# A change to a kernel

A Trainium2 kernel in raw Bass. Each change is traced through the code before it is run; then its result is given, and at the end why.

## The inputs

From the reference program:

~~~python
D_MODEL = 1024
BATCH = 1
SEQ = 512
DEPTH = 1
D_MIX = D_MODEL
D_ATT = D_MIX // 2
D_HYENA = D_MIX - D_ATT
DIFF_HEAD_DIM = 64
V_HEAD_DIM = 2 * DIFF_HEAD_DIM
N_DIFF_HEADS = D_ATT // V_HEAD_DIM
N_HYENA_GROUPS = 8
HYENA_GROUP_DIM = D_HYENA // N_HYENA_GROUPS
D_IN = 3 * D_ATT + 3 * D_HYENA
HYENA_SHORT_CONV = 3
HYENA_EMB_DIM = 33
HYENA_FILTER_ORDER = 64
HYENA_DECAY_TARGET = 1e-2
HYENA_FAST_DECAY = 0.3
HYENA_SLOW_DECAY = 1.5
D_FF = 2816
REL_BUCKETS = 32
REL_MAX_DIST = 128
Q_BLOCK = 128
RMS_EPS = 1e-6
kernel_name = "hymba_diffattn_hyena_macaron_encoder"
F32 = jnp.float32
_drawn_inputs = setup_inputs
def setup_inputs(seed: int = 0) -> dict:
    key = jax.random.key(seed)
    ks = iter(jax.random.split(key, 48))
    def nrm(shape, scale):
        return jax.random.normal(next(ks), shape, F32) * scale
    def gain(shape):
        return 1.0 + nrm(shape, 0.02)
    D, L, FO, E = D_MODEL, DEPTH, HYENA_FILTER_ORDER, HYENA_EMB_DIM
    return {
        "x": nrm((BATCH, SEQ, D), 1.0),
        "rel_bias": nrm((REL_BUCKETS, N_DIFF_HEADS), 0.2),
        "ffn1_norm": gain((L, D)),
        "ffn1_w_gate": nrm((L, D, D_FF), D ** -0.5),
        "ffn1_w_up": nrm((L, D, D_FF), D ** -0.5),
        "ffn1_w_down": nrm((L, D_FF, D), D_FF ** -0.5),
        "mix_norm": gain((L, D)),
        "w_in": nrm((L, D, D_IN), D ** -0.5),
        "lambda_q1": nrm((L, DIFF_HEAD_DIM), 0.1),
        "lambda_k1": nrm((L, DIFF_HEAD_DIM), 0.1),
        "lambda_q2": nrm((L, DIFF_HEAD_DIM), 0.1),
        "lambda_k2": nrm((L, DIFF_HEAD_DIM), 0.1),
        "diff_subln": gain((L, V_HEAD_DIM)),
        "hy_conv_w": nrm((L, HYENA_SHORT_CONV, 3 * D_HYENA), HYENA_SHORT_CONV ** -0.5),
        "hy_conv_b": nrm((L, 3 * D_HYENA), 0.02),
        "hy_f_w1": nrm((L, E, FO), E ** -0.5),
        "hy_f_b1": nrm((L, FO), 0.02),
        "hy_f_w2": nrm((L, FO, FO), FO ** -0.5),
        "hy_f_b2": nrm((L, FO), 0.02),
        "hy_f_w3": nrm((L, FO, FO), FO ** -0.5),
        "hy_f_b3": nrm((L, FO), 0.02),
        "hy_f_w4": nrm((L, FO, 2 * D_HYENA), FO ** -0.5),
        "hy_f_freq": gain((L, FO)),
        "hy_bias": nrm((L, D_HYENA), 1.0),
        "hy_out_norm": gain((L, D_HYENA)),
        "w_out": nrm((L, D_MIX, D), D_MIX ** -0.5),
        "ffn2_norm": gain((L, D)),
        "ffn2_w_gate": nrm((L, D, D_FF), D ** -0.5),
        "ffn2_w_up": nrm((L, D, D_FF), D ** -0.5),
        "ffn2_w_down": nrm((L, D_FF, D), D_FF ** -0.5),
        "final_norm": gain((D,)),
    }
def setup_inputs(seed=0):
    import zlib
    import numpy as np
    out = dict(_drawn_inputs(seed))
    spreads = {}
    factors = {'ffn1_norm': 4.617,
     'lambda_k1': 8.0,
     'lambda_q2': 8.0,
     'diff_subln': 7.276,
     'hy_conv_b': 2.856,
     'hy_f_b1': 3.487,
     'hy_f_b2': 3.319,
     'hy_f_b3': 2.706,
     'hy_f_freq': 5.004,
     'hy_out_norm': 5.692,
     'ffn2_norm': 8.0,
     'final_norm': 2.777}
    for name, (base, spread) in spreads.items():
        noise = np.random.default_rng([zlib.crc32(name.encode()), seed]).standard_normal(out[name].shape)
        drawn = base * np.exp(spread * noise) if base else spread * noise
        out[name] = __import__('jax').numpy.asarray(drawn.astype(out[name].dtype))
    for name, factor in factors.items():
        out[name] = (out[name] * factor).astype(out[name].dtype)
    return out
~~~

## The kernel

This version passes the check below. Parts that the changes do not touch are left out, as marked.

~~~python
from contextlib import ExitStack
import math
import numpy as np
import concourse.bass as bass
from concourse import mybir
F32 = mybir.dt.float32
F32R = mybir.dt.float32r
ALU = mybir.AluOpType
ACT = mybir.ActivationFunctionType
AX = mybir.AxisListType
P = 128
D = 1024
S = 512
FF = 2816
KD = D // P
NF = FF // P
NT = S // P
HEADS = 4
DK = 64
NG = 4
# ... lines 21 to 34 left out
N_MIX = N_DOWN1 + 3 * KD
N_OUT = N_MIX + 6 * HEADS
N_FF2 = N_OUT + KD
N_DOWN2 = N_FF2 + 2 * NF
N_END = N_DOWN2 + 3 * KD
assert all(n % RAW == 0 for n in (N_DOWN1, N_MIX, N_OUT, N_FF2, N_DOWN2, N_END))
X_BANKS = (4, 5, 6, 1, 3, 7, 4, 5)
KEPT_BY_ACT = 2
WARM = 10
# ... lines 44 to 58 stand in the diff
for _name, _n in (("ffn1_norm", KD), ("mix_norm", KD), ("ffn2_norm", KD), ("final_norm", KD),
                  ("conv_w", 36), ("conv_b", 12), ("hy_out_norm", NG),
                  ("subln", 1)):
# ... lines 62 to 67 left out
def build(nc, a, out):
    ctx = ExitStack()
    with ctx:
# ... lines 71 to 89 left out
        ident, _ = place("ident", [P, P])
# ... lines 91 to 93 left out
        eps, _ = place("eps", [P, 1])
# ... lines 95 to 98 left out
        mix_r, _ = place("mix_r", [P, 48])
# ... lines 100 to 123 left out
        bias, bias_at = place("bias", [P, 2, bias_w])
        q_t, q_t_at = place("q_t", [P, S])
        k_t, k_t_at = place("k_t", [P, S])
        v_t, _ = place("v_t", [P, S])
        v_nat, _ = place("v_nat", [P, NT, P])
# ... lines 129 to 156 left out
        squares_h, _ = place("squares_h", [P, NG, S], at=hdiff_at)
# ... lines 158 to 174 left out
        bank = [ctx.enter_context(nc.psum_tensor(f"bank{i}", [P, S], F32)) for i in range(8)]
# ... lines 176 to 190 left out
        x_turned, resid_set, resid_sq, ssq_added, x_hi_made, x_split = (
            sem(n) for n in ("x_turned", "resid_set", "resid_sq", "ssq_added", "x_hi_made", "x_split"))
# ... lines 193 to 202 left out
        proj_read, score_sum, logit_set, prob_set, attn_set, r0_set = (
            sem(n) for n in ("proj_read", "score_sum", "logit_set", "prob_set", "attn_set", "r0_set"))
        v_turned, v_set, attn_turned, attn_t_set, pv_sum, att_sq, att_o_set = (
            sem(n) for n in ("v_turned", "v_set", "attn_turned", "attn_t_set", "pv_sum", "att_sq", "att_o_set"))
# ... lines 207 to 210 left out
        ends_zero, long_odd, long_sum, long_half, long_read, hy_o_set = (
            sem(n) for n in ("ends_zero", "long_odd", "long_sum", "long_half", "long_read", "hy_o_set"))
        hy_sq, hy_col_sum, hy_root, hy_inv, hy_wide, hy_spread, hy_scaled, mh_hi_made, mh_split = (
            sem(n) for n in ("hy_sq", "hy_col_sum", "hy_root", "hy_inv", "hy_wide", "hy_spread", "hy_scaled",
                             "mh_hi_made", "mh_split"))
        att_col_sum, att_mean, att_root, att_inv, att_spread, att_scaled, ma_hi_made, ma_split, out_sum = (
            sem(n) for n in ("att_col_sum", "att_mean", "att_root", "att_inv", "att_spread", "att_scaled",
# ... lines 218 to 220 left out
        dve_chain = sem("dve_chain")
        def wait(eng, s, count):
            if not (isinstance(count, int) and count <= 0):
                eng.wait_ge(s, count)
        def number(n0, stride=0, i=0):
# ... lines 226 to 230 left out
        GAIN = ["ffn1_norm", "mix_norm", "ffn2_norm", "final_norm"]
# ... lines 232 to 235 left out
        def _(sp):
            def load(src, kb, n0, stride=0, i=0):
                slot = n0 % RAW
                wait(sp, w_split, number(n0 - RAW + 1, stride, i))
                dst = raw[:, slot, 0:kb, :]
                if src.shape[1] != kb:
                    dst = dst.rearrange("p (k j) c -> p k (j c)", j=2)
                sp.dma_start(dst, src).then_inc(raw_landed[slot], 16)
            def others():
                sp.dma_start(z_t[:], a["c_z"]).then_inc(mlp_landed, 16)
                with nc.allow_non_contiguous_dma(reason="columns of constants"):
                    for k, name in enumerate(("hy_f_b1", "hy_f_b2", "hy_f_b3", "hy_f_freq")):
                        sp.dma_start(mlp_c[:, k:k + 1], a[name].rearrange("o f -> f o")).then_inc(mlp_landed, 16)
                    for name, key in (("mix_norm", "mix_norm"), ("ffn2_norm", "ffn2_norm"),
                                      ("conv_b", "hy_conv_b"), ("hy_out_norm", "hy_out_norm"),
                                      ("subln", "diff_subln")):
                        src = a[key].rearrange("o (k p) -> p (o k)", p=P)
                        sp.dma_start(cols[:, COLS[name]:COLS[name] + src.shape[1]], src).then_inc(cols_landed, 16)
# ... lines 254 to 268 left out
            def mlp_weights():
                sp.wait_ge(lam_dot, 2)
                for dst, name in ((w1, "hy_f_w1"), (w2, "hy_f_w2"), (w3, "hy_f_w3")):
                    sp.dma_start(dst[:], a[name][0]).then_inc(mlp_landed, 16)
# ... lines 273 to 314 left out
            for n, (part, pair) in enumerate(OUT_TILES):
                load(w[:, 4 * part:4 * part + 4, 2 * pair * P:2 * (pair + 1) * P], KD, N_OUT + n)
                if n == 1:
                    sp.wait_ge(resid_saved, 16)
                    sp.wait_ge(long_sum, NG)
# ... lines 320 to 330 left out
        def _(pool):
            nc.gpsimd.memset(ones[:], 1.0).then_inc(consts_set, 1)
            nc.gpsimd.memset(eps[:], EPS).then_inc(consts_set, 1)
# ... lines 334 to 338 left out
            def squares(s):
                wait(pool, ssq_summed, s - 1)
# ... lines 341 to 352 left out
            pool.wait_ge(w_used, N_MIX)
            nc.gpsimd.memset(zpad[:], 0.0).then_inc(pads_set, 1)
            for h in range(HEADS):
                wait(pool, logit_set, 2 * NT * (h - 1))
                toeplitz = bass.AP(vec_dram.tensor, vec_dram.offset + h * 2 * S, [[1, P], [1, bias_w]])
                pool.dma_start(bias[:, h % 2, :], toeplitz).then_inc(bias_landed[h % 2], 16)
# ... lines 359 to 361 left out
        def _(act):
            act.dma_start(ident[:], a["c_ident"]).then_inc(ident_landed, 16)
            act.dma_start(gain_rows[:], a["ffn1_norm"].rearrange("o (k p) -> (o k) p", p=P)).then_inc(gain_landed, 16)
            def split(kb, n0, stride=0, i=0):
                slot, half = n0 % RAW, n0 % SPLIT
                act.wait_ge(raw_landed[slot], number(16 * (n0 // RAW + 1), 16 * stride // RAW, i))
                wait(act, w_used, number(n0 - SPLIT + 1, stride, i))
                nc.scalar.copy(w_hi[:, half, 0:kb, :], raw[:, slot, 0:kb, :]).then_inc(w_hi_made, 1)
            def resid_block(s, j, stride=0, i=0):
                at = number(j, stride, i)
                act.wait_ge(resid_set, number(KD * (s - 1) + j + 1, stride, i))
                act.wait_ge(ssq_added, number((KD + 1) * (s - 1) + j + 1, stride, i))
                nc.scalar.activation(sq[:, j % 2, :], resid[:, at, :], ACT.Square).then_inc(resid_sq, 1)
                if s < 3:
                    nc.scalar.activation(x_hi[:, at, :], resid[:, at, :], ACT.Copy,
                                         scale=cols[:, bass.ds(at + COLS[GAIN[s]], 1)]).then_inc(x_hi_made, 1)
            def root(s):
                act.wait_ge(ssq_summed, s)
                nc.scalar.activation(x_r[:, 4:8], bank[7][:, 0:NT], ACT.Sqrt, bias=eps[:], scale=1.0 / D).then_inc(root_made, 1)
# ... lines 381 to 383 left out
            def gate_up(ffn, n_first, i, first=False):
                for b in range(2):
# ... lines 386 to 401 left out
                    wait(act, h_made, number(f0 - 1, 2, i))
# ... lines 403 to 406 left out
                    nc.scalar.copy(h_hi[:, number(b, 2, i), :], bank[2 + b][:]).then_inc(h_hi_made, 1)
# ... lines 408 to 415 left out
            def x_high(j):
                act.wait_ge(x_turned, j + 1)
                nc.scalar.activation(x_hi[:, j, :], bank[X_BANKS[j]][:], ACT.Copy,
                                     scale=col("ffn1_norm", j)).then_inc(x_hi_made, 1)
            def x_keep(j):
                act.wait_ge(x_split, j + 1)
                nc.scalar.copy(resid[:, j, :], bank[X_BANKS[j]][:]).then_inc(x_kept_act, 1)
            def x_squares(t0, t1):
                for t in range(t0, t1):
                    wait(act, x_sq, t)
                    nc.scalar.activation(sq[:].rearrange("p b s -> p (b s)"), x_nat[:, t, :], ACT.Square,
                                         accum_out=x_r[:, t:t + 1]).then_inc(x_sq, 1)
            def x_roots():
                act.wait_ge(x_sq, NT)
                nc.scalar.activation(x_r[:, 4:8], x_r[:, 0:4], ACT.Sqrt, bias=eps[:], scale=1.0 / D).then_inc(x_root, 1)
# ... lines 431 to 451 left out
            act.wait_ge(w_used, N_MIX)
# ... lines 453 to 457 left out
            def exps(h, qb):
                for c in range(2):
                    n = 2 * (NT * h + qb) + c
                    act.wait_ge(logit_set, n + 1)
                    wait(act, attn_set, NT * h + qb)
                    at = 16 + 2 * (NT * h + qb) + c
                    nc.scalar.activation(prob[:, c, :], logit[:, c, :], ACT.Exp, bias=stat[:, c:c + 1],
                                         scale=-1.0, accum_out=stat[:, at:at + 1]).then_inc(prob_set, 1)
            def tap(n):
                m, g = SEQ[n]
                act.wait_ge(proj_read, n + 1)
                if m > 3:
                    wait(act, vx_set, g)
                dst = x0c[:, g, :] if m == 3 else conv[:, m - 4, :]
                nc.scalar.activation(dst, zpad[:, m - 3, 1:S + 1], ACT.Identity, bias=col("conv_b", 4 * (m - 3) + g),
                                     scale=col("conv_w", 12 + 4 * (m - 3) + g)).then_inc(tap_set, 1)
            def kernel_even(k):
                act.wait_ge(kern_sum, k + 1)
                nc.scalar.copy(ksig[:, k, :], bank[4 + 2 * (k % 2)][:]).then_inc(kern_even, 1)
            def turned_values(g):
                act.wait_ge(vx_turned, g + 1)
                nc.scalar.copy(vx_nat[:, :, g * P:(g + 1) * P],
                               bank[4 + g][:].rearrange("p (t c) -> p t c", t=NT)).then_inc(vx_nat_set, 1)
            def qk_high(h, m):
                hi, src = ((q_hi, q_t), (k_hi, k_t))[m]
                act.wait_ge(proj_read, TILE_OF[m, h] + 1)
# ... lines 484 to 490 stand in the diff
                    act.wait_ge(attn_turned, NT * h + kt + 1)
                    nc.scalar.copy(attn_t[:, kt, :], bank[4 + kt % 2][:]).then_inc(attn_t_set, 1)
            def attended(h):
                act.wait_ge(pv_sum, h + 1)
                nc.scalar.activation(attn_t[:, 0, :], bank[6][:], ACT.Square).then_inc(att_sq, 1)
                nc.scalar.copy(att_o[:, h, :], bank[6][:]).then_inc(att_o_set, 1)
            def forward_even(f):
                if f:
                    act.wait_ge(dft_sum, 8)
                for k in range(2):
                    act.wait_ge(dft_sum, 4 * f + 2 * k + 1)
                    nc.scalar.copy((sig0, sig1)[f][:, 2 * k, :], bank[FORWARD_BANKS[2 * k]][:]).then_inc(spec_even, 1)
            def long_sines(g):
                if g == 0:
                    act.wait_ge(ends_zero, 1)
                act.wait_ge(long_odd, g + 1)
                wait(act, long_read, g - 1)
                nc.scalar.copy(conv[:, g % 2, 1:FQ + 1], bank[6][:, 0:FQ]).then_inc(long_half, 1)
# ... lines 509 to 526 stand in the diff
            def hy_high(g):
                act.wait_ge(hy_scaled, g + 1)
                nc.scalar.activation(mh_hi[:, g, :], hy_o[:, g, :], ACT.Copy, scale=col("hy_out_norm", g)).then_inc(mh_hi_made, 1)
            def att_high(h):
                act.wait_ge(att_scaled, h + 1)
                nc.scalar.activation(ma_hi[:, h, :].rearrange("p (t q) -> p t q", t=NT), back_to_front(att_o[:, h, :]),
                                     ACT.Copy, scale=col("subln")).then_inc(ma_hi_made, 1)
            split(8, N_MIX + 1)
# ... lines 535 to 584 left out
            split(8, N_MIX + 21)
            tap(19)
            exps(2, 2)
            split(8, N_MIX + 22)
            exps(2, 3)
            qk_high(3, 0)
            attn_turns(2, (0, 1))
            split(8, N_MIX + 23)
            qk_high(3, 1)
            attn_turns(2, (2, 3))
# ... lines 595 to 628 stand in the diff
            att_high(2)
            split(8, N_OUT + 3)
            att_roots(1)
            split(8, N_OUT + 4)
            att_high(3)
            for n in range(4, KD):
                split(8, N_OUT + n + 1)
                resid_block(2, 2 * (n - 4))
                resid_block(2, 2 * (n - 4) + 1)
            gate_up(1, N_FF2, 0, first=True)
# ... lines 639 to 643 left out
            nc.scalar.activation(rcol[:, 0:NT], bank[7][:, 0:NT], ACT.Sqrt, bias=eps[:], scale=1.0 / D).then_inc(col_root, 1)
            act.wait_ge(rcol_set, 1)
            for t in range(NT):
                act.wait_ge(fin_turned, 2 * t + 1)
                nc.scalar.activation(o_nat[:, t, 0:4 * P], bank[2 * t][:], ACT.Copy, scale=rcol[:, 4 + t:5 + t]).then_inc(out_even, 1)
        @block.vector
        def _(dve):
# ... lines 651 to 655 left out
            def split(kb, n0, stride=0, i=0):
                slot, half = n0 % RAW, n0 % SPLIT
                dve.wait_ge(w_hi_made, number(n0 + 1, stride, i))
                nc.vector.tensor_tensor(w_lo[:, half, 0:kb, :], raw[:, slot, 0:kb, :],
                                        w_hi[:, half, 0:kb, :].bitcast(F32), ALU.subtract).then_inc(w_split, 1)
            def resid_add(s, j, stride=0, i=0):
                at = number(j, stride, i)
                per = PER_BLOCK[s]
                if s == 2:
                    if j % 2 == 0:
                        dve.wait_ge(out_sum, j // 2 + 1)
                    else:
                        dve.wait_ge(w_used, N_OUT + OUT_TILES.index((0, j // 2)) + 1)
                    dve.wait_ge(resid_back, 16)
                    acc = bank[OUT_BANKS[j // 2][j % 2]][:]
                else:
                    dve.wait_ge(w_used, number(N_STAGE[s] + per * (j + 1), per * stride, i))
# ... lines 673 to 678 left out
            def x_low(j):
                dve.wait_ge(x_hi_made, j + 1)
                nc.vector.scalar_tensor_tensor(x_lo[:, j, :], bank[X_BANKS[j]][:], col("ffn1_norm", j),
                                               x_hi[:, j, :].bitcast(F32), ALU.mult, ALU.subtract).then_inc(x_split, 1)
            def x_inverse():
                dve.wait_ge(x_root, 1)
                nc.vector.reciprocal(x_r[:, 8:12], x_r[:, 4:8]).then_inc(x_inv, 1)
# ... lines 686 to 689 left out
            def resid_split(s, j, stride=0, i=0):
                at = number(j, stride, i)
                dve.wait_ge(x_hi_made, number(KD * s + j + 1, stride, i))
                nc.vector.scalar_tensor_tensor(x_lo[:, at, :], resid[:, at, :], cols[:, bass.ds(at + COLS[GAIN[s]], 1)],
                                               x_hi[:, at, :].bitcast(F32), ALU.mult, ALU.subtract).then_inc(x_split, 1)
            def invert(s):
                dve.wait_ge(root_made, s)
                nc.vector.reciprocal(x_r[:, 8:12], x_r[:, 4:8]).then_inc(tok_inv, 1)
# ... lines 698 to 798 left out
            def project(n):
                m, g = SEQ[n]
                dve.wait_ge(w_used, N_MIX + n + 1)
                src, r = bank[n % 2][:], rinv[:]
                dst = (q_t, k_t, v_t)[m][:] if m < 3 else zpad[:, m - 3, 1:S + 1]
                if m == 0:
                    src, r = (x.rearrange("p (t q) -> p t q", t=NT) for x in (src, r))
                    dst = back_to_front(dst)
                nc.vector.tensor_tensor(dst, src, r, ALU.mult).then_inc(proj_read, 1)
            def split_qk(h, m):
                dve.wait_ge(qk_hi_made, 2 * h + m + 1)
                lo, src, hi = ((q_lo, q_t, q_hi), (k_lo, k_t, k_hi))[m]
                nc.vector.tensor_tensor(lo[:], src[:], hi[:].bitcast(F32), ALU.subtract).then_inc(qk_split, 1)
            def filters(t):
# ... lines 813 to 815 left out
                wait(dve, filt_set, 2 * t)
# ... lines 817 to 825 left out
            def taps(n):
                m, g = SEQ[n]
                dst = x0c[:, g, :] if m == 3 else conv[:, m - 4, :]
                dve.wait_ge(tap_set, TAPPED.index(n) + 1)
                link(nc.vector.scalar_tensor_tensor(dst, zpad[:, m - 3, 0:S], col("conv_w", 4 * (m - 3) + g), dst, ALU.mult, ALU.add))
                link(nc.vector.scalar_tensor_tensor(dst, zpad[:, m - 3, 2:S + 2], col("conv_w", 24 + 4 * (m - 3) + g), dst,
                                                    ALU.mult, ALU.add))
                if m == 5:
                    link(nc.vector.tensor_tensor(zpad[:, 2, 1:S + 1], conv[:, 0, :], conv[:, 1, :], ALU.mult))
                    z = zpad[:, 2, :]
                    back_from = lambda at: bass.AP(z.tensor, z.offset + at, [z.ap[0], [-1, FQ]])
                    nc.vector.tensor_tensor(vx[:, g, 0:FQ], z[:, 1 + FQ:1 + S], back_from(1 + FQ), ALU.add)
                    nc.vector.tensor_tensor(vx[:, g, FQ:S], back_from(1 + S), z[:, 1:1 + FQ], ALU.subtract).then_inc(vx_set, 1)
            def logits(h, qb):
                if qb == 0:
                    dve.wait_ge(bias_landed[h % 2], 16 * (h // 2 + 1))
                for c in range(2):
                    n = 2 * (NT * h + qb) + c
                    dve.wait_ge(score_sum, n + 1)
                    wait(dve, prob_set, n - 1)
# ... lines 846 to 848 left out
            def combine(h, qb):
# ... lines 850 to 858 left out
                if qb == NT - 1:
                    sums = stat[:, 16 + 2 * NT * h:16 + 2 * NT * (h + 1)].rearrange("p (t c) -> p t c", c=2)
                    nc.vector.reciprocal(stat[:, 48 + NT * h:48 + NT * (h + 1)], sums[:, :, 0]).then_inc(r0_set, 1)
            def kernel_spectrum(k):
# ... lines 863 to 865 left out
                dst = kern_p if k < 2 else kern_q
# ... lines 867 to 871 left out
                nc.vector.tensor_tensor(dst[:, 2 + f, :], x, y, ALU.subtract).then_inc(kern_set, 1)
# ... lines 873 to 925 left out
            def long_read_out(g):
                dve.wait_ge(long_half, g + 1)
                dve.wait_ge(long_sum, g + 1)
                b, c, o = bank[INV_BANKS[g]][:], conv[:, g % 2, :], hy_o[:, g, :]
                def pick(ap, at, *dims):
                    return bass.AP(ap.tensor, ap.offset + at, [ap.ap[0], *dims])
                nc.vector.tensor_tensor(pick(o, FQ, [2, P], [1, 2]), pick(b, 0, [1, P], [P + 1, 2]), pick(c, 0, [1, P], [P + 1, 2]),
                                        ALU.add)
                nc.vector.tensor_tensor(pick(o, FQ - 1, [-2, P], [-1, 2]), pick(b, P + 1, [1, P], [-P, 2]),
                                        pick(c, P + 1, [1, P], [-P, 2]), ALU.subtract).then_inc(long_read, 1)
# ... lines 936 to 945 stand in the diff
            def hy_low(g):
                dve.wait_ge(mh_hi_made, g + 1)
                nc.vector.scalar_tensor_tensor(mh_lo[:, g, :], hy_o[:, g, :], col("hy_out_norm", g), mh_hi[:, g, :].bitcast(F32),
                                               ALU.mult, ALU.subtract).then_inc(mh_split, 1)
            def att_means(h):
                dve.wait_ge(att_col_sum, h + 1)
                dve.wait_ge(r0_set, h + 1)
                mean, r0 = stat[:, 64 + NT * h:64 + NT * (h + 1)], stat[:, 48 + NT * h:48 + NT * (h + 1)]
# ... lines 954 to 960 stand in the diff
                nc.vector.tensor_tensor(inv, inv, stat[:, 48 + NT * h0:48 + NT * h1], ALU.mult).then_inc(att_inv, 1)
            def att_scale(h):
                dve.wait_ge(att_spread, h + 1)
# ... lines 964 to 1067 left out
            split(8, N_MIX + 22)
# ... lines 1069 to 1071 left out
            split(8, N_MIX + 23)
            logits(3, 0)
            combine(3, 0)
            project(22)
# ... lines 1076 to 1104 stand in the diff
            att_inverse(0)
            for h in range(3):
                att_scale(h)
            split(8, N_OUT + 2)
# ... lines 1109 to 1111 left out
            split(8, N_OUT + 3)
# ... lines 1113 to 1126 left out
            down(3, 1, last=True)
            dve.wait_ge(col_root, 1)
            nc.vector.reciprocal(rcol[:, 4:8], rcol[:, 0:4]).then_inc(rcol_set, 1)
            dve.wait_ge(rcol_set, 1)
            for t in range(NT):
                dve.wait_ge(fin_turned, 2 * t + 2)
# ... lines 1133 to 1139 stand in the diff
                for k, (hi, lo) in enumerate(operand):
                    if ready:
                        pe.wait_ge(ready[0], ready[1] + k + 1)
# ... lines 1143 to 1150 stand in the diff
            def sum_squares(s):
                pe.wait_ge(ssq_added, (KD + 1) * s + 1)
                for t in range(NT):
                    ins = nc.tensor.matmul(bank[7][:, t:t + 1], ssq[:, t * P:(t + 1) * P], ones[:, 0:1], start=True, stop=True)
                ins.then_inc(ssq_summed, 1)
            def spread_tokens(s):
                pe.wait_ge(tok_inv, s)
                for t in range(NT):
                    ins = nc.tensor.matmul(bank[7][:, t * P:(t + 1) * P], x_r[:, 8 + t:9 + t].to_broadcast([P, P]), ident[:],
                                           start=True, stop=True)
                ins.then_inc(tok_spread, 1)
            def gate_up(ffn, n_first, i, first=False):
                for b in range(2):
                    f0 = NF * ffn + b
                    n = n_first + 2 * b
                    if first and ffn == 0:
# ... lines 1167 to 1173 stand in the diff
                    wait(pe, h_split, number(f0 - 1, 2, i))
                    tile(bank[b][:], x_ops, n, 4, i, ready=(x_split, 16 * ffn) if first and b == 0 else None)
# ... lines 1176 to 1182 stand in the diff
                        mlp((4 * i + j) // 2)
                    wait(pe, resid_set, number(KD * (s - 1) + j - 1, 4, i))
                    for c, (k0, kb) in enumerate(CHUNKS):
                        tile(bank[4 + j % 2][:], h_ops[k0:k0 + kb], N_STAGE[s] + 3 * j + c, 12, i,
                             first=c == 0, last=c == 2,
                             ready=(h_split, NF * (s // 2) + k0) if first and j == 0 else None)
            def mlp(k):
                src = (z_t, act3, act3)[k][:]
                if k == 0:
                    pe.wait_ge(mlp_landed, 16 * 8)
                wait(pe, mlp_act, k)
                nc.tensor.matmul(bank[6][0:FO, :], (w1, w2, w3)[k][:], src, start=True, stop=True).then_inc(mlp_sum, 1)
            def x_turn(k):
                pe.wait_ge(x_landed[k], 16)
                for j in (2 * k, 2 * k + 1):
                    if j >= 6:
                        pe.wait_ge(x_kept_act, j - 5)
                        pe.wait_ge(x_split, j - 5)
# ... lines 1201 to 1203 left out
            def x_part(n, ks):
                for k in ks:
                    pe.wait_ge(x_split, k + 1)
# ... lines 1207 to 1212 left out
            def x_spreads():
# ... lines 1214 to 1224 left out
            nc.tensor.transpose(bank[2][:, 0:KD], gain_rows[:], ident[0:KD, 0:KD]).then_inc(gain_turned, 1)
# ... lines 1226 to 1236 left out
            for i in range(4):
                gate_up(0, N_FF1, i, first=i == 0)
            pe.wait_ge(late_landed, 32)
            for k in range(2):
                nc.tensor.matmul(bank[4 + k][0:HEADS, :], rel[:], onehot[:, k * S:(k + 1) * S],
                                 start=True, stop=True).then_inc(vec_sum, 1)
            with pe.Fori(4, NF // 2) as i:
                gate_up(0, N_FF1, i)
# ... lines 1245 to 1253 stand in the diff
                    part, block = slice(DK * c, DK * (c + 1)), slice(qb * P, (qb + 1) * P)
                    nc.tensor.matmul(bank[2 + c][:], q_hi[part, block], k_hi[part, :], start=True, stop=False)
                    nc.tensor.matmul(bank[2 + c][:], q_hi[part, block], k_lo[part, :], start=False, stop=False)
                    nc.tensor.matmul(bank[2 + c][:], q_lo[part, block], k_hi[part, :], start=False,
# ... lines 1258 to 1261 left out
            def filters(t):
                if t == 1:
                    pe.wait_ge(root_made, 1)
                wait(pe, filt_read, 2 * (t - 1))
# ... lines 1266 to 1268 left out
            def kernel_sums(k):
                f = k % 2
                pe.wait_ge(filt_set, 2 * NT)
                wait(pe, kern_set, k - 1)
# ... lines 1273 to 1277 left out
            def turn_values(g):
                pe.wait_ge(kern_set, (3, 3, 4, 4)[g])
                pe.wait_ge(vx_set, g + 1)
                for t in range(NT):
                    ins = nc.tensor.transpose(bank[4 + g][:, t * P:(t + 1) * P], vx[:, g, of_parity(t)], ident[:])
                ins.then_inc(vx_turned, 1)
            def turn_v(h):
# ... lines 1285 to 1293 stand in the diff
                wait(pe, spec_read, f)
                for k, table in enumerate((cos_u, cos_u, sin_u, sin_u)):
                    part = slice(f * P, (f + 1) * P)
                    ins = nc.tensor.matmul(bank[FORWARD_BANKS[k]][:], table[:, k % 2, part], vx_nat[:, (0, 2, 1, 3)[k], :],
                                           start=True, stop=k > 0)
                    if k == 0:
                        ins = nc.tensor.matmul(bank[FORWARD_BANKS[k]][:], end_u[:, part], vx_nat[0:1, 1, :], start=False, stop=True)
                    ins.then_inc(dft_sum, 1)
            def turn(h, kt):
                wait(pe, attn_t_set, NT * h + kt - 1)
# ... lines 1304 to 1307 left out
            def attend_turns(h):
                pe.wait_ge(spec_read, 2)
                if h == 3:
                    pe.wait_ge(long_read, NG)
                pe.wait_ge(attn_set, NT * (h + 1))
                turn(h, 0)
                turn(h, 1)
            def attend(h):
                wait(pe, att_o_set, h)
                pe.wait_ge(v_set, h + 1)
                for kt in range(NT):
                    pe.wait_ge(attn_t_set, NT * h + kt + 1)
                    ins = nc.tensor.matmul(bank[6][:], v_nat[:, kt, :], attn_t[:, kt, :], start=kt == 0, stop=kt == NT - 1)
                    if kt + 2 < NT:
                        turn(h, kt + 2)
# ... lines 1323 to 1330 stand in the diff
                    ins = nc.tensor.matmul(bank[7][:, at:at + 1], attn_t[:, 0, t * P:(t + 1) * P], ones[:, 0:1],
                                           start=True, stop=True)
                ins.then_inc(att_col_sum, 1)
            def att_spreads(h):
                pe.wait_ge(att_inv, 1 if h < 3 else 2)
# ... lines 1336 to 1342 stand in the diff
                    at = 96 + NT * h + t
                    ins = nc.tensor.matmul(bank[ATT_BANKS[h]][:, t * P:(t + 1) * P], stat[:, at:at + 1].to_broadcast([P, P]), ident[:],
                                           start=True, stop=True)
                ins.then_inc(att_spread, 1)
            def inverse(g):
# ... lines 1348 to 1354 stand in the diff
                    nc.tensor.matmul(bank[6][:, 0:P], kern_p[:, f, part], sin_i[:, f, 0:P], start=f == 0, stop=False)
                for f in range(2):
                    ins = nc.tensor.matmul(bank[6][:, P:2 * P], kern_p[:, 2 + f, part], sin_i[:, f, P:], start=False, stop=f == 1)
                ins.then_inc(long_odd, 1)
                for f in range(2):
                    nc.tensor.matmul(dst[:, 0:P + 1], kern_q[:, f, part], cos_i[:, f, 0:P + 1], start=f == 0, stop=False)
                for f in range(2):
                    ins = nc.tensor.matmul(dst[:, P + 1:2 * P + 1], kern_q[:, 2 + f, part], cos_i[:, f, P + 1:], start=False, stop=f == 1)
# ... lines 1363 to 1384 stand in the diff
                ins.then_inc(hy_spread, 1)
            def out_half(n, jj):
                part, pair = OUT_TILES[n]
                pe.wait_ge(w_split, N_OUT + n + 1)
                if part and jj == 0:
                    if pair == 1:
                        pe.wait_ge(hy_scaled, NG)
                    elif pair == 2:
                        pe.wait_ge(attn_t_set, NT * HEADS)
                    elif pair == 3:
                        pe.wait_ge(att_o_set, HEADS)
                if part and pair == 3 and jj:
                    pe.wait_ge(att_scaled, HEADS)
                hi, lo = ((ma_hi, ma_lo), (mh_hi, mh_lo))[part]
                half = n % SPLIT
                dst = bank[OUT_BANKS[pair][jj]][:]
                for k in range(4):
                    if part:
# ... lines 1403 to 1405 left out
                    nc.tensor.matmul(dst, w_hi[:, half, 2 * k + jj, :], hi[:, k, :], start=part == 1 and k == 0, stop=False)
                    nc.tensor.matmul(dst, w_hi[:, half, 2 * k + jj, :], lo[:, k, :], start=False, stop=False)
                    ins = nc.tensor.matmul(dst, w_lo[:, half, 2 * k + jj, :], hi[:, k, :], start=False, stop=part == 0 and k == 3)
                if jj:
# ... lines 1410 to 1417 stand in the diff
                        dst = bank[OUT_BANKS[0][jj]][:]
# ... lines 1419 to 1433 stand in the diff
            filters(1)
            project(3)
            filters(2)
# ... lines 1437 to 1455 left out
            scores(0, 1)
            project(11)
            scores(0, 2)
# ... lines 1459 to 1465 stand in the diff
            project(14)
            scores(1, 1)
            turn_v(1)
            project(15)
            scores(1, 2)
# ... lines 1471 to 1477 stand in the diff
            project(18)
            scores(2, 1)
            turn_v(2)
            project(19)
            scores(2, 2)
# ... lines 1483 to 1511 stand in the diff
            att_sums(3)
            out_tile(2)
# ... lines 1514 to 1517 left out
            gate_up(1, N_FF2, 0, first=True)
# ... lines 1519 to 1593 left out
~~~

## The check

Each version is built for the chip and then run in the instruction-level simulator with its race detector on. The run must end, and the outputs must be finite and agree with the reference within bounds. A version can fail by a data race, a semaphore race, a deadlock, NaN or inf, wrong values, a read of memory that it has not written, or a refusal by the build. The simulator fills memory that was never written with NaN and refuses most reads of bytes that still belong to an earlier tile.

## Change 1, to the kernel above

~~~diff
--- before.py
+++ after.py
@@ -44,15 +44,16 @@
 OUT_TILES = [(1, 0), (1, 1), (1, 2), (1, 3), (0, 0), (0, 1), (0, 2), (0, 3)]
 OUT_BANKS = [(0, 1), (2, 3), (4, 5), (6, 7)]
 SEQ = [(4, 0), (5, 0), (4, 1), (5, 1), (4, 2), (5, 2), (4, 3), (5, 3)]
-SEQ += [(m, h) for h in range(HEADS) for m in (0, 1, 2, 3)]
+SEQ += [(m, h) for h in range(HEADS) for m in ((0, 1, 2, 3) if h < 3 else (0, 1, 3, 2))]
 TILE_OF = {mg: n for n, mg in enumerate(SEQ)}
 TAPPED = [n for n, (m, g) in enumerate(SEQ) if m >= 3]
 FQ = S // 2
 FORWARD_BANKS = (4, 5, 6, 7)
-INV_BANKS = (4, 5, 4, 5)
-SPREAD_BANKS = (2, 3, 2, 3)
+INV_BANKS = (4, 5, 1, 4)
+TURN_BANKS = (7, 7, 7, 6)
+SPREAD_BANKS = (2, 3, 7, 2)
 ATT_BANKS = (6, 7, 6, 7)
-ROOTS = ((0, 3), (3, 4))
+ATT_ROOTS = ((0, 3), (3, 4))
 LEAST = 3.0e38
 COLS = {}
 _at = 0
@@ -484,7 +485,7 @@
                 nc.scalar.copy(hi[:], src[:]).then_inc(qk_hi_made, 1)
             def v_natural(h):
                 act.wait_ge(v_turned, h + 1)
-                nc.scalar.copy(v_nat[:], bank[7][:].rearrange("p (t c) -> p t c", t=NT)).then_inc(v_set, 1)
+                nc.scalar.copy(v_nat[:], bank[TURN_BANKS[h]][:].rearrange("p (t c) -> p t c", t=NT)).then_inc(v_set, 1)
             def attn_turns(h, kts):
                 wait(act, att_col_sum, h)
                 for kt in kts:
@@ -509,18 +510,16 @@
             def mix_square(g):
                 act.wait_ge(hy_o_set, g + 1)
                 nc.scalar.activation(squares_h[:, g, :], hy_o[:, g, :], ACT.Square).then_inc(hy_sq, 1)
-            def hy_roots(part):
-                g0, g1 = ROOTS[part]
-                act.wait_ge(hy_col_sum, g1)
-                src = bank[7][:, 16 + 8 * g0:16 + 8 * g1]
-                nc.scalar.activation(mix_r[:, 8 * g0:8 * g1], src, ACT.Sqrt, bias=eps[:], scale=1.0 / 64).then_inc(hy_root, 1)
+            def hy_roots():
+                act.wait_ge(hy_col_sum, NG)
+                nc.scalar.activation(mix_r[:, 0:8 * NG], bank[0][:, 0:8 * NG], ACT.Sqrt, bias=eps[:], scale=1.0 / 64).then_inc(hy_root, 1)
             def att_roots(part):
-                h0, h1 = ROOTS[part]
+                h0, h1 = ATT_ROOTS[part]
                 act.wait_ge(att_mean, h1)
                 nc.scalar.activation(stat[:, 80 + NT * h0:80 + NT * h1], stat[:, 64 + NT * h0:64 + NT * h1], ACT.Sqrt,
                                      bias=eps[:], scale=1.0 / P).then_inc(att_root, 1)
             def hy_widen(g):
-                act.wait_ge(hy_inv, 1 if g < 3 else 2)
+                act.wait_ge(hy_inv, 1)
                 few = mix_r[:, 8 * g:8 * g + 8]
                 nc.scalar.copy(squares_h[:, g, :].rearrange("p (c w) -> p c w", w=64),
                                bass.AP(few.tensor, few.offset, [few.ap[0], [1, 8], [0, 64]])).then_inc(hy_wide, 1)
@@ -595,34 +594,33 @@
             attended(2)
             exps(3, 0)
             split(8, N_OUT)
+            tap(22)
+            long_sines(0)
             exps(3, 1)
-            v_natural(3)
-            long_sines(0)
             long_sines(1)
+            long_sines(2)
             mix_square(0)
             exps(3, 2)
-            long_sines(2)
+            long_sines(3)
             mix_square(1)
-            long_sines(3)
             mix_square(2)
             exps(3, 3)
-            hy_roots(0)
+            mix_square(3)
+            hy_roots()
             att_roots(0)
             hy_widen(0)
             hy_widen(1)
+            split(8, N_OUT + 1)
             attn_turns(3, (0, 1))
-            split(8, N_OUT + 1)
-            tap(23)
-            attn_turns(3, (2, 3))
             hy_widen(2)
-            mix_square(3)
+            hy_widen(3)
+            v_natural(3)
             hy_high(0)
             hy_high(1)
-            attended(3)
-            hy_roots(1)
-            hy_widen(3)
             hy_high(2)
             hy_high(3)
+            attn_turns(3, (2, 3))
+            attended(3)
             split(8, N_OUT + 2)
             att_high(0)
             att_high(1)
@@ -936,10 +934,9 @@
             def gate_long(g):
                 dve.wait_ge(long_read, g + 1)
                 nc.vector.tensor_tensor(hy_o[:, g, :], hy_o[:, g, :], x0c[:, g, :], ALU.mult).then_inc(hy_o_set, 1)
-            def hy_inverse(part):
-                g0, g1 = ROOTS[part]
-                dve.wait_ge(hy_root, part + 1)
-                nc.vector.reciprocal(mix_r[:, 8 * g0:8 * g1], mix_r[:, 8 * g0:8 * g1]).then_inc(hy_inv, 1)
+            def hy_inverse():
+                dve.wait_ge(hy_root, 1)
+                nc.vector.reciprocal(mix_r[:, 0:8 * NG], mix_r[:, 0:8 * NG]).then_inc(hy_inv, 1)
             def hy_scale(g):
                 dve.wait_ge(hy_spread, g + 1)
                 nc.vector.tensor_tensor(hy_o[:, g, :], hy_o[:, g, :], bank[SPREAD_BANKS[g]][:], ALU.mult).then_inc(hy_scaled, 1)
@@ -954,7 +951,7 @@
                 link(nc.vector.tensor_tensor(mean, bank[7][:, NT * h:NT * (h + 1)], r0, ALU.mult))
                 nc.vector.tensor_tensor(mean, mean, r0, ALU.mult).then_inc(att_mean, 1)
             def att_inverse(part):
-                h0, h1 = ROOTS[part]
+                h0, h1 = ATT_ROOTS[part]
                 dve.wait_ge(att_root, part + 1)
                 inv = stat[:, 96 + NT * h0:96 + NT * h1]
                 link(nc.vector.reciprocal(inv, stat[:, 80 + NT * h0:80 + NT * h1]))
@@ -1076,29 +1073,28 @@
             logits(3, 1)
             split(8, N_OUT)
             combine(3, 1)
+            taps(22)
             long_read_out(0)
             gate_long(0)
             long_read_out(1)
             gate_long(1)
+            long_read_out(2)
             logits(3, 2)
+            gate_long(2)
             combine(3, 2)
             att_means(2)
-            long_read_out(2)
-            gate_long(2)
+            long_read_out(3)
             logits(3, 3)
-            long_read_out(3)
+            gate_long(3)
             combine(3, 3)
-            hy_inverse(0)
+            hy_inverse()
             project(23)
             hy_scale(0)
             split(8, N_OUT + 1)
             hy_scale(1)
-            taps(23)
-            gate_long(3)
             hy_low(0)
             hy_low(1)
             hy_scale(2)
-            hy_inverse(1)
             hy_low(2)
             hy_scale(3)
             hy_low(3)
@@ -1133,7 +1129,7 @@
                 nc.vector.tensor_scalar(o_nat[:, t, 4 * P:], bank[2 * t + 1][:], rcol[:, 4 + t:5 + t], None, ALU.mult).then_inc(out_odd, 1)
         @block.tensor
         def _(pe):
-            def tile(dst, operand, n0, stride=0, i=0, first=True, last=True, ready=None, between=None, at=KD // 2):
+            def tile(dst, operand, n0, stride=0, i=0, first=True, last=True, ready=None, between=None):
                 half = n0 % SPLIT
                 pe.wait_ge(w_split, number(n0 + 1, stride, i))
                 kb = len(operand)
@@ -1143,8 +1139,8 @@
                     nc.tensor.matmul(dst, w_hi[:, half, k, :], hi, start=first and k == 0, stop=False)
                     nc.tensor.matmul(dst, w_hi[:, half, k, :], lo, start=False, stop=False)
                     ins = nc.tensor.matmul(dst, w_lo[:, half, k, :], hi, start=False, stop=last and k == kb - 1)
-                    if between and k == at:
-                        between()
+                    if between and k in between:
+                        between[k]()
                 ins.then_inc(w_used, 1)
             x_ops = [(x_hi[:, k, :], x_lo[:, k, :]) for k in range(KD)]
             h_ops = [(h_hi[:, k, :], h_lo[:, k, :]) for k in range(NF)]
@@ -1167,7 +1163,7 @@
                         if b == 0:
                             continue
                         pe.wait_ge(x_kept, 2)
-                        tile(bank[1][:], x_ops, 2, between=x_spreads)
+                        tile(bank[1][:], x_ops, 2, between={KD // 2: x_spreads})
                         pe.wait_ge(x_kept, 3)
                         tile(bank[3][:], x_ops, 3)
                         continue
@@ -1176,7 +1172,7 @@
                     if first and b == 0:
                         sum_squares(2 * ffn)
                     tile(bank[2 + b][:], x_ops, n + 1, 4, i,
-                         between=(lambda: spread_tokens(2 * ffn)) if first and b == 0 else None)
+                         between={KD // 2: lambda: spread_tokens(2 * ffn)} if first and b == 0 else None)
             def down(s, i, first=False, mlps=False):
                 for j in range(4):
                     if mlps and 4 * i + j in (1, 3, 5):
@@ -1245,9 +1241,11 @@
             pe.wait_ge(vec_set, 2)
             down(1, 0, first=True, mlps=True)
             down(1, 1, mlps=True)
-            def project(n, between=None, at=KD // 2):
+            def project(n, between=None):
                 wait(pe, proj_read, n - 1)
-                tile(bank[n % 2][:], x_ops, N_MIX + n, ready=(x_split, KD) if n == 0 else None, between=between, at=at)
+                if n == 23:
+                    pe.wait_ge(long_read, 3)
+                tile(bank[n % 2][:], x_ops, N_MIX + n, ready=(x_split, KD) if n == 0 else None, between=between)
             def scores(h, qb):
                 for c in range(2):
                     wait(pe, logit_set, 2 * (NT * h + qb) + c - 1)
@@ -1285,9 +1283,12 @@
                 pe.wait_ge(proj_read, TILE_OF[2, h] + 1)
                 pe.wait_ge(spec_read, 2)
                 wait(pe, v_set, h)
-                wait(pe, att_mean, h - 1)
+                if h == 3:
+                    pe.wait_ge(long_half, NG)
+                else:
+                    wait(pe, att_mean, h - 1)
                 for t in range(NT):
-                    ins = nc.tensor.transpose(bank[7][:, t * P:(t + 1) * P], v_t[:, t * P:(t + 1) * P], ident[:])
+                    ins = nc.tensor.transpose(bank[TURN_BANKS[h]][:, t * P:(t + 1) * P], v_t[:, t * P:(t + 1) * P], ident[:])
                 ins.then_inc(v_turned, 1)
             def forward(f):
                 pe.wait_ge(vx_nat_set, NG)
@@ -1323,8 +1324,9 @@
                 ins.then_inc(pv_sum, 1)
             def att_sums(h):
                 pe.wait_ge(att_sq, h + 1)
-                pe.wait_ge(v_set, min(h + 2, HEADS))
+                pe.wait_ge(v_set, min(h + 2, 3))
                 if h == HEADS - 1:
+                    pe.wait_ge(hy_scaled, 3)
                     pe.wait_ge(att_scaled, 3)
                 for t in range(NT):
                     at = NT * h + t
@@ -1336,7 +1338,7 @@
                 if h == 0:
                     pe.wait_ge(att_o_set, HEADS)
                 if h == 1:
-                    pe.wait_ge(hy_root, 2)
+                    pe.wait_ge(hy_scaled, 3)
                 if h == 2:
                     pe.wait_ge(att_scaled, 1)
                 for t in range(NT):
@@ -1348,7 +1350,8 @@
                 pe.wait_ge(spec_set, 2)
                 pe.wait_ge(attn_t_set, NT * 3)
                 pe.wait_ge(att_o_set, 3)
-                wait(pe, long_read, g - 1)
+                if g == 3:
+                    pe.wait_ge(long_read, 1)
                 dst, part = bank[INV_BANKS[g]], slice(g * P, (g + 1) * P)
                 wait(pe, long_half, g)
                 for f in range(2):
@@ -1363,22 +1366,20 @@
                 ins.then_inc(long_sum, 1)
             def hy_sums(g):
                 pe.wait_ge(hy_sq, g + 1)
-                if g == 0:
-                    pe.wait_ge(v_set, HEADS)
-                    pe.wait_ge(att_mean, 3)
-                if g == 3:
-                    pe.wait_ge(hy_root, 1)
+                pe.wait_ge(proj_read, 23)
                 for t in range(NT):
-                    at = 16 + 8 * g + 2 * t
-                    ins = nc.tensor.matmul(bank[7][:, at:at + 2], squares_h[:, g, t * P:(t + 1) * P],
+                    at = 8 * g + 2 * t
+                    ins = nc.tensor.matmul(bank[0][:, at:at + 2], squares_h[:, g, t * P:(t + 1) * P],
                                            halves[:, 0:P:64], start=True, stop=True)
                 ins.then_inc(hy_col_sum, 1)
             def spread(g):
                 pe.wait_ge(hy_wide, g + 1)
                 if g < 2:
                     pe.wait_ge(logit_set, 2 * NT * HEADS)
+                elif g == 2:
+                    pe.wait_ge(att_mean, 3)
                 else:
-                    pe.wait_ge(hy_scaled, g - 1)
+                    pe.wait_ge(hy_scaled, 1)
                 for t in range(NT):
                     ins = nc.tensor.matmul(bank[SPREAD_BANKS[g]][:, t * P:(t + 1) * P], squares_h[:, g, t * P:(t + 1) * P], ident[:],
                                            start=True, stop=True)
@@ -1410,8 +1411,10 @@
                     ins.then_inc(w_used, 1)
                 elif not part:
                     ins.then_inc(out_sum, 1)
-            def first_out(between):
+            def first_out():
                 pe.wait_ge(w_split, N_OUT + 1)
+                pe.wait_ge(hy_root, 1)
+                pe.wait_ge(proj_read, 24)
                 for k in range(4):
                     pe.wait_ge(mh_split, k + 1)
                     for jj in range(2):
@@ -1419,15 +1422,13 @@
                         nc.tensor.matmul(dst, w_hi[:, 0, 2 * k + jj, :], mh_hi[:, k, :], start=k == 0, stop=False)
                         nc.tensor.matmul(dst, w_hi[:, 0, 2 * k + jj, :], mh_lo[:, k, :], start=False, stop=False)
                         ins = nc.tensor.matmul(dst, w_lo[:, 0, 2 * k + jj, :], mh_hi[:, k, :], start=False, stop=False)
-                    if k == 1:
-                        between()
                 ins.then_inc(w_used, 1)
             def out_tile(n):
                 out_half(n, 0)
                 out_half(n, 1)
             project(0)
             sum_squares(1)
-            project(1, between=lambda: spread_tokens(1))
+            project(1, between={KD // 2: lambda: spread_tokens(1)})
             project(2)
             pe.wait_ge(filt_landed, 16 * 5)
             filters(0)
@@ -1459,7 +1460,7 @@
             turn_v(0)
             project(12)
             scores(0, 3)
-            project(13, between=lambda: attend_turns(0), at=6)
+            project(13, between={6: lambda: attend_turns(0)})
             attend(0)
             pe.wait_ge(qk_split, 4)
             scores(1, 0)
@@ -1471,7 +1472,7 @@
             att_sums(0)
             project(16)
             scores(1, 3)
-            project(17, between=lambda: attend_turns(1), at=6)
+            project(17, between={6: lambda: attend_turns(1)})
             attend(1)
             pe.wait_ge(qk_split, 6)
             scores(2, 0)
@@ -1483,29 +1484,29 @@
             att_sums(1)
             project(20)
             scores(2, 3)
-            project(21, between=lambda: attend_turns(2), at=6)
+            project(21, between={6: lambda: attend_turns(2)})
             attend(2)
             pe.wait_ge(qk_split, 8)
             scores(3, 0)
             project(22)
             inverse(0)
             scores(3, 1)
-            turn_v(3)
             inverse(1)
+            inverse(2)
             scores(3, 2)
             att_sums(2)
-            inverse(2)
             inverse(3)
+            hy_sums(0)
             scores(3, 3)
-            for g in range(3):
-                hy_sums(g)
-            project(23, between=lambda: attend_turns(3), at=6)
+            hy_sums(1)
+            project(23, between={1: lambda: hy_sums(2), 4: lambda: hy_sums(3), 6: lambda: attend_turns(3)})
             spread(0)
             spread(1)
+            turn_v(3)
+            spread(2)
+            spread(3)
+            first_out()
             attend(3)
-            hy_sums(3)
-            spread(2)
-            first_out(between=lambda: spread(3))
             for h in range(3):
                 att_spreads(h)
             out_tile(1)
~~~

### Trace

1. Hunks in order.
- SEQ: for h=3 the order becomes (0,3),(1,3),(3,3),(2,3), so tile 22 is x0 (m=3) and tile 23 is v. INV_BANKS is (4,5,1,4), TURN_BANKS is new, SPREAD_BANKS is (2,3,7,2), ROOTS is renamed.
- ACT: v_natural reads TURN_BANKS. hy_roots becomes one instruction on bank 0. hy_widen waits hy_inv 1. The tail is reordered.
- DVE: one hy_inverse, ATT_ROOTS, taps(22) moved early, tail reordered.
- PE: `between` becomes a dict. project(23) waits long_read 3. turn_v(3) goes to bank 6. New waits in att_sums, att_spreads, inverse, hy_sums, spread, first_out. The tail is reordered.

2. SEQ and names. SEQ[22]=(3,3), SEQ[23]=(2,3). Weight loads are in left-out lines (273 to 314), presumably using SEQ. TAPPED becomes 0..7, 11, 15, 19, 22, so TAPPED.index(22)=11, and `tap(22)` is the 12th tap. TILE_OF[2,3]=23 makes turn_v(3) wait proj_read 24. The v_t write at project 23 overwrites v_t of head 2, read by turn_v(2). The DVE project waits only w_used for tile 23. PE ran turn_v(2) before project(19), and completes in order, so w_used 24 covers it. zpad[:,0] at project(22) overwrites what taps(19) read on DVE and tap(19) read on ACT. Printed DVE project waits only w_used; DVE taps(19) would precede it, and it waited on tap_set for tap(19). The write of zpad by project(22) follows the linked taps(19) on the same queue, in left-out lines 1069 to 1071 or before; the passing code had the same relation for 23.

3. ACT tap(22): waits proj_read 23. DVE: project(22) precedes logits(3,1), combine(3,1), taps(22). The tap_set wait is 12. ACT order: exps(3,0), split(N_OUT), tap(22), long_sines(0), exps(3,1). DVE split(N_OUT) waits w_hi_made, which is available. No cycle: tap needs project(22), which needs PE project(22), which sits before inverse(0). project(22) needs w_split N_MIX+23, that is split(N_MIX+22), which DVE does earlier. x0c group 3 is written by tap, then read by gate_long(3) much later, behind link chains.
`dst` x0c[:,3] is written by taps with link. Does gate_long's read wait? taps(22)'s second stt is linked, and link presumably waits dve_chain. Its body is left out; earlier uses read linked results right afterwards.

4. Does long_sines(0) writing conv collide with taps? For m=3, dst is x0c, so conv is not touched. Sines use conv[:, g%2]; long_sines(g) waits long_read g-1. g=2 needs 1, g=3 needs 2.

5. PE inverse banks. inverse(0): bank 4 and bank 6. inverse(1): bank 5, bank 6 after long_half 1. inverse(2): bank 1, bank 6 after long_half 2. Who used bank 1 last? project(21), whose readout is proj_read 22. PE project(22) waited proj_read 21 (n-1) only. Then scores(3,0): `pe.wait_ge(qk_split, 8)` precedes it. qk_split 8 comes from split_qk(3,1), after qk_hi_made 8, whose ACT qk_high(3,1) waits proj_read TILE_OF[1,3]+1 = 22. So proj_read 22 is reached. Bank 1 is free for inverse(2).
inverse(3): bank 4 waits long_read 1, bank 6 waits long_half 3.

6. project(23) uses bank 1 and waits long_read 3, so the read of bank 1 by long_read_out(2) is done. long_read is incremented by the second op; the first op on the same DVE queue reads bank 1 as well, and the engine is FIFO. It also waits proj_read 22. DVE: long_read_out(2) comes before logits(3,2), with no dependence on project(23).

7. Deadlock walk. PE order: scores(3,0), project(22), inverse(0), scores(3,1), inverse(1), inverse(2), scores(3,2), att_sums(2), inverse(3), hy_sums(0), scores(3,3), hy_sums(1), project(23)...
inverse(0) waits attn_t_set 12 and att_o_set 3, from attn_turns(2) and attended(2), before exps(3,0) on ACT. scores(3,1) waits logit_set 2*13-1=25 and 26, met by DVE logits(3,0) (26).
DVE logits(3,1) needs scores(3,1) and prob_set n-1: n=26 needs 25, which exps(3,0) c=0 gives. n=27 needs 26. DVE then split(N_OUT), combine(3,1), which needs exps(3,1). ACT before exps(3,1): tap(22), long_sines(0) (long_odd 1). Both are available.
inverse(1) waits long_half 1, met. inverse(2) waits long_half 2, from long_sines(1) after exps(3,1), which needs logits(3,1). Met.
DVE taps(22), long_read_out(0): long_half 1, long_sum 1. long_read_out(1), then long_read_out(2) needs long_half 3: ACT long_sines(2) waits long_read 1 and long_odd 3. It sits right after long_sines(1). Met. PE scores(3,2) then proceeds; logit_set 28 is met. DVE logits(3,2).
ACT mix_square(0) needs hy_o_set 1. exps(3,2) needs logits(3,2), which needs scores(3,2), met. long_sines(3): long_odd 4, from PE inverse(3) after att_sums(2), which waits att_sq 3 (attended(2)) and v_set min(4,3)=3. Met. long_read 2 is met.
DVE combine(3,2) needs exps(3,2); att_means(2); long_read_out(3) needs long_half 4. Met. mix_square(1), (2) need hy_o_set 3: gate_long(2) precedes combine(3,2). Met. PE hy_sums(0): hy_sq 1. scores(3,3): logit_set 30, met. hy_sums(1): hy_sq 2, met. ACT exps(3,3) needs logits(3,3), which follows long_read_out(3). Met. mix_square(3) needs gate_long(3). Met.

8. project(23) waits w_split for N_MIX+23. DVE split is done. Its between: k=1 hy_sums(2), k=4 hy_sums(3), k=6 attend_turns(3). In-flight matmuls to bank 0 inside bank 1's group are on other banks. attend_turns(3) waits spec_read 2, long_read 4, attn_set 16 (combine(3,3)), then turns into banks 4 and 5. turn waits attn_t_set 11 and 12, met. Bank 4 was read by long_read_out(3); long_read 4 covers it, and bank 5 by long_read 2.
DVE after combine(3,3): hy_inverse waits hy_root 1. ACT hy_roots waits hy_col_sum 4, from hy_sums(3) at k=4, which needs hy_sq 4. Met without k=6. project(23) then needs w_used 24, not blocked.

9. Is bank 0 free for hy_sums? Bank 0 held project(22), read by the DVE project(22), proj_read 23; hy_sums waits 23. Columns 0..31; every matmul has start=True, and each writes two columns complete. start clears bits, not data. Next, the ACT read of bank 0 after hy_col_sum 4. The next writer of bank 0 is first_out, which waits hy_root 1. For a scale-only matmul, stale columns do not matter since k==0 start overwrites.
Bank 0 against mix_r: hy_roots writes 0:32, reciprocal in place, hy_widen reads with hy_inv 1. Each of the 4 groups uses 8 columns, read by `8 * g`. Good.

10. squares_h lies at hdiff_at. Was its region used by another buffer? mix_square(g) writes groups 0 to 3; the alias was last used in an earlier stage. mix_square(3) previously came after attn_turns(3); moving it earlier is only safe if group 3 overlays nothing live. `at=hdiff_at` names hdiff; the placement lines are left out. Its readers would be kernel or spectrum ops, done before inverse. mh_hi, mh_lo, ma_hi placements are left out as well.
hy_widen(g) overwrites squares_h[g], read by hy_sums(g); hy_col_sum 4 precedes hy_inv. Good.

11. PE after project(23): spread(0) bank 2: hy_wide 1, logit_set 32. spread(1) bank 3. ACT: hy_roots, att_roots(0) (att_mean 3), hy_widen(0), (1). Then split(N_OUT+1): needs w_used N_OUT+1-1... `n0 - SPLIT + 1`, with half = n0 % SPLIT. SPLIT is in a left-out line. first_out reads w_hi[:,0] for n=0 and N_OUT%SPLIT, so SPLIT is 2 or so. N_OUT+1-2+1 = N_OUT: w_used N_OUT means all of project(23). project(23) needs attend_turns(3) first, that is attn_set 16. DVE combine(3,3) gives it, before hy_inverse. Good; turns write banks 4 and 5 without waiting for ACT attn_turns(3). turn(3,0) waits attn_t_set 11. Fine.
ACT attn_turns(3,(0,1)): `wait(act, att_col_sum, h)` 3: att_sums(2), met; attn_turned 13, 14, met. hy_widen(2), (3), then v_natural(3) needs v_turned 4.

12. PE turn_v(3): proj_read 24, spec_read 2, v_set 3, long_half 4. Bank 6. Previous bank 6 users: long sines, read by ACT, covered. DVE project(23) comes after hy_inverse. Met. v_nat: ACT writes v_nat for head 3; head 2's readers are attend(2) matmuls, earlier on PE and complete before v_turned. Good. v_natural(3) before attend(3) writes bank 6: attend(3) waits v_set 4 and att_o_set 3. So bank 6 is free.
spread(2): bank 7, att_mean 3, hy_wide 3. Bank 7 previously held turn_v(2) and att_sums(0..2) columns 0..11. Read by att_means(0..2), covered. The ACT does not read bank 7. spread(3): bank 2, hy_scaled 1, hy_wide 4. Good.

13. DVE: hy_scale(0), split(N_OUT+1), hy_scale(1), hy_low(0). hy_low(0) waits mh_hi_made 1, from ACT hy_high(0), after v_natural(3), which needs turn_v(3). PE turn_v(3) follows spread(1) and does not need DVE beyond project(23). Met. hy_low(1). hy_scale(2) needs hy_spread 3, PE ok. hy_low(2) needs hy_high(2): waits hy_scaled 3. hy_scale(3), hy_low(3). Fine.
first_out: w_split N_OUT+1, hy_root 1, proj_read 24, mh_split k+1. Bank 1 was read by project(23), covered.
attend(3) follows: att_o_set 3, v_set 4, attn_t_set 13..; turn(3,2) waits attn_t_set 13, bank 4. ACT attn_turns (2,3) needs attn_turned 15. In order after hy_high(3), which needs hy_scaled 4: DVE hy_scale(3). Fine. attended(3) needs pv_sum 4.
At turn: attn_t buffer slots 0..3; attn_turns(3,(0,1)) writes attn_t[:,0], read by att_sums(2): covered by att_col_sum 3. attn_t[:,1..3] readers were attend(2), in order.

14. After first_out: attended(3) sets att_o_set 4. att_spreads(0): bank 6, att_inv 1, att_o_set 4. ACT split(N_OUT+2) waits w_used N_OUT+1 from first_out. att_spreads(1): bank 7, hy_scaled 3, so bank 7's hy_scale(2) is done. Does att_sums(3) use bank 7 after att_spreads(1)? It waits att_scaled 3. But att_sums(3) reads attn_t[:,0], and nothing writes it between attended(3) and att_sums(3).
att_spreads(2): bank 6, att_scaled 1.
DVE att_inverse(0) after hy_low(3): att_root 1. att_means(3) is in left-out lines.

15. out_tile(1) writes banks 2,3: `pair == 1` waits hy_scaled 4, covering bank 2 (group 3) and bank 3 (group 1). The jj=0 write of bank 2 is after hy_scaled NG. out_tile(2) uses banks 4,5: attn_t_set 16, so ACT reads are complete. out_tile(3): banks 6,7, att_o_set 4 and att_scaled 4; bank 6 for jj=0 needs att_scale(2) read done. att_sums(3) waited att_scaled 3. att_spreads(3) goes to bank 7. Closed.

16. Left-over sequence question: raw loads. Should `mh_hi` overlay x_hi or q/k/v buffers? hy_high(0) formerly ran after attn_turns(3,(2,3)), hence after project(23); it now follows v_natural(3), still after project(23) on PE through v_turned 4. v_t or v_nat overlay on mh_*: hy_low(0) waits hy_high(0), which follows v_turned 4 on ACT, so v_t is dead by then; v_nat is still live until attend(3). In the old order attended(3) came after hy_high(0), (1) but before hy_high(2), (3), so an overlay of mh groups 2 and 3 on v_nat or attn_t would be newly exposed. v_nat is `place("v_nat", ...)` with no returned address kept, so nothing overlays it by an address of its own. prob, logit and attn placements are left out; the attn blocks kt=2,3 of head 3 are read by turn(3,2) and turn(3,3), now after hy_high(2), (3) and hy_low. Old hy_low(2) followed hy_inverse(1) but its mh_hi write came after attended(3). Whether mh_hi sits on attn cannot be told from the printed lines.

17. DVE same-engine hazards. gate_long(g) waits long_read g+1; gate_long(2) after logits is fine. hy_scale reads hy_o behind PE spread. hy_o[:,3] is squared by mix_square(3) and hy_scale(3) writes after hy_spread 4, which follows hy_sq 4 via hy_col_sum. Any zpad read by taps(22) overwritten later is none: project(23) writes v_t. v_t's previous contents were covered in step 2.
ACT `stat` slot and bias double buffers are unaffected.
x_hi and x_lo last read by project(23); ma_hi or mh_hi on x_hi needs PE past project(23), which hy_high(0) has through v_turned.

18. Weighing. Every printed wait chain closes, on banks 0, 1, 2, 4, 6 and 7. The riskiest new access is project(23) writing bank 1 after inverse(2), closed by `pe.wait_ge(long_read, 3)`; next is turn_v(3) in bank 6, closed by `pe.wait_ge(long_half, NG)`. The remaining exposure is in unprinted placements, where mh_hi groups 2 and 3 are now written before attend(3). The forecast is a pass; a data race over an overlay would be the likeliest failure.

Verdict before the run: it passes the check (chance of passing: 77 in 100).

### Result

The version passed the check.

## Why change 1 passed

A near version failed with a data race:

~~~text
PsumBankConflict: PSUM bank conflict (core 0): DVE READ(bank7) and the earlier PE WRITE(bank7) both use PSUM bank 7, partitions 0-31, and nothing orders them: the earlier instruction is PE instruction #2456 and engine DVE is only synchronized with PE instructions through #2444.
Prior Instruction I-4893 :  PE Matmult out=[dt.float32@bank7_set+22:[[512, 128], [1, 2]]] in=[dt.float32@halves_57_set:[[128, 128], [64, 2]], dt.float32@squares_h_116_set+384:[[2048, 128], [1, 128]]] start_tensor_calc=True stop_tensor_calc=True tile_size=(128, 128) tile_position=(0, 0)  update:S[hy_col_sum]++1
[cut]
~~~

From that version to this one (the hunks that bear on the fault; 4 others are left out):

~~~diff
--- before.py
+++ after.py
@@ -52,5 +52,5 @@
 INV_BANKS = (4, 5, 1, 4)
 TURN_BANKS = (7, 7, 7, 6)
-SPREAD_BANKS = (2, 3, 2, 3)
+SPREAD_BANKS = (2, 3, 7, 2)
 ATT_BANKS = (6, 7, 6, 7)
 ATT_ROOTS = ((0, 3), (3, 4))
@@ -513,5 +513,5 @@
             def hy_roots():
                 act.wait_ge(hy_col_sum, NG)
-                nc.scalar.activation(mix_r[:, 0:8 * NG], bank[7][:, 16:16 + 8 * NG], ACT.Sqrt, bias=eps[:], scale=1.0 / 64).then_inc(hy_root, 1)
+                nc.scalar.activation(mix_r[:, 0:8 * NG], bank[0][:, 0:8 * NG], ACT.Sqrt, bias=eps[:], scale=1.0 / 64).then_inc(hy_root, 1)
             def att_roots(part):
                 h0, h1 = ATT_ROOTS[part]
@@ -1366,10 +1367,8 @@
             def hy_sums(g):
                 pe.wait_ge(hy_sq, g + 1)
-                if g == 0:
-                    pe.wait_ge(v_set, 3)
-                    pe.wait_ge(att_mean, 2)
+                pe.wait_ge(proj_read, 23)
                 for t in range(NT):
-                    at = 16 + 8 * g + 2 * t
-                    ins = nc.tensor.matmul(bank[7][:, at:at + 2], squares_h[:, g, t * P:(t + 1) * P],
+                    at = 8 * g + 2 * t
+                    ins = nc.tensor.matmul(bank[0][:, at:at + 2], squares_h[:, g, t * P:(t + 1) * P],
                                            halves[:, 0:P:64], start=True, stop=True)
                 ins.then_inc(hy_col_sum, 1)
@@ -1378,6 +1377,8 @@
                 if g < 2:
                     pe.wait_ge(logit_set, 2 * NT * HEADS)
+                elif g == 2:
+                    pe.wait_ge(att_mean, 3)
                 else:
-                    pe.wait_ge(hy_scaled, g - 1)
+                    pe.wait_ge(hy_scaled, 1)
                 for t in range(NT):
                     ins = nc.tensor.matmul(bank[SPREAD_BANKS[g]][:, t * P:(t + 1) * P], squares_h[:, g, t * P:(t + 1) * P], ident[:],
@@ -1413,4 +1414,6 @@
             def first_out():
                 pe.wait_ge(w_split, N_OUT + 1)
+                pe.wait_ge(hy_root, 1)
+                pe.wait_ge(proj_read, 24)
                 for k in range(4):
                     pe.wait_ge(mh_split, k + 1)
~~~

The easiest place to break was PSUM bank 7, where `att_sums(2)` leaves columns that `att_means(2)` reads on DVE. In the near version `hy_sums` also wrote bank 7 and, besides `hy_sq`, waited only `v_set` 3 and `att_mean` 2. The message names a write at `bank7_set+22` with `hy_col_sum`. With `at = 16 + 8 * g + 2 * t`, that is g=0, t=3. DVE was ordered with PE only through #2444, before #2456. The DVE reader is likely `att_means(2)`, which publishes `att_mean` 3. Disjoint columns do not help, because the message and the PSUM skill page count conflicts by bank and quadrant.

Here the sums go to `bank[0][:, at:at + 2]`, columns 0 to 31. `pe.wait_ge(proj_read, 23)` puts them after DVE has read project(22) from that bank. The ACT read in `hy_roots` is fenced from the next writer by `pe.wait_ge(hy_root, 1)` in `first_out`.

Bank 7 is reused only later, when `spread(2)` writes it because `SPREAD_BANKS[2]` is 7. `pe.wait_ge(att_mean, 3)` orders that after `att_means(2)`. `spread(3)` reuses bank 2 behind `pe.wait_ge(hy_scaled, 1)`.

On a chip. No chip run of this version is shown, and a pass in the simulator leaves that open.

The trace in hindsight. The forecast was right. Steps 9 and 12 decided it: bank 0 behind `proj_read` 23 and `hy_root` 1, bank 7 behind `att_mean` 3. Step 18 ranked bank 1 as riskiest, while the near run shows bank 7 was the tight place.

Step 12 is false in "The ACT does not read bank 7": `v_natural(2)` copies `bank[TURN_BANKS[2]]`, which is bank 7. It is covered because `att_sums(2)` waits `v_set` 3.

Step 16's "so nothing overlays it" is a guess, since placements are left out. Steps 2, 3, 10 and 11 also rest on unprinted lines: loads, `link`, `hdiff_at` and SPLIT. The pass settles the doubt about mh_hi groups 2 and 3 for the simulator only.

To carry over. When small sums are issued earlier into a shared PSUM bank, check that the writer waits for every other engine's last read of that whole bank, even at other columns, and that the bank's next writer waits for the sums' reader.
